# Filler matmuls on the PE around the norm transposes and in the late forgetting-attention steps

A Trainium2 kernel in raw Bass, reviewed for correctness before it was run.

## The reference

~~~python
import math
import jax, jax.numpy as jnp
from jax import lax
import numpy as np
D_MODEL = 1024
BATCH = 1
SEQ = 512
DEPTH = 2
CHUNK = 64
Q_BLOCK = 128
HEAD_DIM = 64
N_HEADS_DIFF = 4
DIFF_V_DIM = 2 * HEAD_DIM
N_HEADS_SB = 8
N_HEADS_FOX = 8
W_DIFF = N_HEADS_DIFF * DIFF_V_DIM
W_SB = N_HEADS_SB * HEAD_DIM
W_FOX = N_HEADS_FOX * HEAD_DIM
D_MIX = W_DIFF + W_SB + W_FOX
ROT_DIM = HEAD_DIM // 4
ROPE_THETA = 500000.0
NORM_EPS = 1e-6
IN_SPLITS = [W_DIFF, W_DIFF, W_DIFF, W_DIFF,
             W_SB, W_SB, W_SB, W_SB,
             W_FOX, W_FOX, W_FOX, W_FOX,
             N_HEADS_FOX]
D_IN = sum(IN_SPLITS)
def rms_norm(x, gain):
    xf = x.astype(jnp.float32)
    y = xf * lax.rsqrt(jnp.mean(xf * xf, axis=-1, keepdims=True) + NORM_EPS)
    return (y * gain.astype(jnp.float32)).astype(x.dtype)
def rope_tables(seq):
    pos = jnp.arange(seq, dtype=jnp.float32)
    inv_freq = ROPE_THETA ** (-jnp.arange(0, ROT_DIM, 2, dtype=jnp.float32) / ROT_DIM)
    ang = pos[:, None] * inv_freq[None, :]
    return jnp.cos(ang), jnp.sin(ang)
def apply_partial_rope(t, cos, sin):
    rot, rest = t[..., :ROT_DIM], t[..., ROT_DIM:]
    r1, r2 = rot[..., :ROT_DIM // 2], rot[..., ROT_DIM // 2:]
    rot = jnp.concatenate([r1 * cos - r2 * sin, r2 * cos + r1 * sin], axis=-1).astype(t.dtype)
    return jnp.concatenate([rot, rest], axis=-1)
def diff_attention(q, k, v, lam, lambda_init, sub_gain):
    seq = q.shape[3]
    scale = q.shape[-1] ** -0.5
    chunk_id = jnp.arange(seq) // CHUNK
    outs = []
    for i in range(seq // Q_BLOCK):
        q0, q1 = i * Q_BLOCK, (i + 1) * Q_BLOCK
        s = jnp.einsum('bhcqd,bhckd->bhcqk', q[:, :, :, q0:q1], k[:, :, :, :q1]).astype(jnp.float32) * scale
        allowed = chunk_id[:q1][None, :] <= chunk_id[q0:q1][:, None]
        p = jax.nn.softmax(jnp.where(allowed, s, -jnp.inf), axis=-1)
        w = p[:, :, 0] - lam * p[:, :, 1]
        outs.append(jnp.einsum('bhqk,bhkd->bhqd', w, v[:, :, :q1].astype(jnp.float32)))
    o = jnp.concatenate(outs, axis=2)
    return rms_norm(o, sub_gain) * (1.0 - lambda_init)
def stick_breaking_attention(q, k, v):
    seq = q.shape[2]
    scale = q.shape[-1] ** -0.5
    pos = jnp.arange(seq)
    outs = []
    for i in range(seq // Q_BLOCK):
        q0, q1 = i * Q_BLOCK, (i + 1) * Q_BLOCK
        z = jnp.einsum('bhqd,bhkd->bhqk', q[:, :, q0:q1], k[:, :, :q1]).astype(jnp.float32) * scale
        strict = pos[:q1][None, :] < pos[q0:q1][:, None]
        log_keep = jnp.where(strict, jax.nn.log_sigmoid(-z), 0.0)
        log_rest = lax.cumsum(log_keep, axis=3, reverse=True) - log_keep
        a = jnp.where(strict, jnp.exp(jax.nn.log_sigmoid(z) + log_rest), 0.0)
        outs.append(jnp.einsum('bhqk,bhkd->bhqd', a, v[:, :, :q1].astype(jnp.float32)))
    return jnp.concatenate(outs, axis=2)
def forgetting_attention(q, k, v, cum_log_f):
    seq = q.shape[2]
    scale = q.shape[-1] ** -0.5
    pos = jnp.arange(seq)
    outs = []
    for i in range(seq // Q_BLOCK):
        q0, q1 = i * Q_BLOCK, (i + 1) * Q_BLOCK
        logits = jnp.einsum('bhqd,bhkd->bhqk', q[:, :, q0:q1], k[:, :, :q1]).astype(jnp.float32) * scale
        logits = logits + cum_log_f[:, :, q0:q1, None] - cum_log_f[:, :, None, :q1]
        causal = pos[:q1][None, :] <= pos[q0:q1][:, None]
        p = jax.nn.softmax(jnp.where(causal, logits, -jnp.inf), axis=-1)
        outs.append(jnp.einsum('bhqk,bhkd->bhqd', p, v[:, :, :q1].astype(jnp.float32)))
    return jnp.concatenate(outs, axis=2)
def hybrid_layer(x, w_in, f_bias, lam_vec, subln, w_out, g_pre, g_post, layer_idx, cos, sin):
    b, s, _ = x.shape
    dt = x.dtype
    h = rms_norm(x, g_pre)
    p = h @ w_in
    split_at = np.cumsum(IN_SPLITS)[:-1].tolist()
    qa, ka, va, ga, qs, ks, vs, gs, qf, kf, vf, gf, ff = jnp.split(p, split_at, axis=-1)
    def heads(t, n, d):
        return t.reshape(b, s, n, d).transpose(0, 2, 1, 3)
    def merge(t):
        return t.transpose(0, 2, 1, 3).reshape(b, s, -1).astype(dt)
    qa = apply_partial_rope(qa.reshape(b, s, N_HEADS_DIFF, 2, HEAD_DIM).transpose(0, 2, 3, 1, 4), cos, sin)
    ka = apply_partial_rope(ka.reshape(b, s, N_HEADS_DIFF, 2, HEAD_DIM).transpose(0, 2, 3, 1, 4), cos, sin)
    lambda_init = 0.8 - 0.6 * math.exp(-0.3 * layer_idx)
    lv = lam_vec.astype(jnp.float32)
    lam = jnp.exp(jnp.sum(lv[0] * lv[1])) - jnp.exp(jnp.sum(lv[2] * lv[3])) + lambda_init
    ya = merge(diff_attention(qa, ka, heads(va, N_HEADS_DIFF, DIFF_V_DIM), lam, lambda_init, subln))
    ya = ya * jax.nn.silu(ga)
    yb = merge(stick_breaking_attention(heads(qs, N_HEADS_SB, HEAD_DIM), heads(ks, N_HEADS_SB, HEAD_DIM),
                                        heads(vs, N_HEADS_SB, HEAD_DIM)))
    yb = yb * jax.nn.silu(gs)
    log_f = jax.nn.log_sigmoid((ff + f_bias).astype(jnp.float32)).transpose(0, 2, 1)
    cum_log_f = jnp.cumsum(log_f, axis=-1)
    yc = merge(forgetting_attention(heads(qf, N_HEADS_FOX, HEAD_DIM), heads(kf, N_HEADS_FOX, HEAD_DIM),
                                    heads(vf, N_HEADS_FOX, HEAD_DIM), cum_log_f))
    yc = yc * jax.nn.silu(gf)
    y = jnp.concatenate([ya, yb, yc], axis=-1) @ w_out
    return x + rms_norm(y, g_post)
def first_inputs(seed: int = 0) -> dict:
    key = jax.random.key(seed)
    ks = jax.random.split(key, 8)
    x = jax.random.normal(ks[0], (BATCH, SEQ, D_MODEL), jnp.float32)
    w_in = jax.random.normal(ks[1], (DEPTH, D_MODEL, D_IN), jnp.float32) * D_MODEL ** -0.5
    forget_bias = jax.random.uniform(ks[2], (DEPTH, N_HEADS_FOX), jnp.float32, minval=1.0, maxval=4.0)
    diff_lambda = 0.1 * jax.random.normal(ks[3], (DEPTH, 4, HEAD_DIM), jnp.float32)
    diff_subln = 1.0 + 0.02 * jax.random.normal(ks[4], (DEPTH, DIFF_V_DIM), jnp.float32)
    w_out = jax.random.normal(ks[5], (DEPTH, D_MIX, D_MODEL), jnp.float32) * D_MIX ** -0.5
    pre_norm = 1.0 + 0.02 * jax.random.normal(ks[6], (DEPTH, D_MODEL), jnp.float32)
    post_norm = 1.0 + 0.02 * jax.random.normal(ks[7], (DEPTH, D_MODEL), jnp.float32)
    return {"x": x, "w_in": w_in, "forget_bias": forget_bias, "diff_lambda": diff_lambda,
            "diff_subln": diff_subln, "w_out": w_out, "pre_norm": pre_norm, "post_norm": post_norm}
def first_block(x, w_in, forget_bias, diff_lambda, diff_subln, w_out, pre_norm, post_norm):
    cos, sin = rope_tables(x.shape[1])
    for l in range(DEPTH):
        x = hybrid_layer(x, w_in[l], forget_bias[l], diff_lambda[l], diff_subln[l], w_out[l],
                         pre_norm[l], post_norm[l], l, cos, sin)
    return x
DEPTH_2 = 1
D_RNN = 1024
N_LRU_BLOCKS = 16
LRU_BLOCK = D_RNN // N_LRU_BLOCKS
CONV_WIDTH = 4
LRU_C = 8.0
ATTN_GROUPS = ((128, 1), (512, 4), (2048, 16))
N_GROUPS = len(ATTN_GROUPS)
HEADS_PER_GROUP = 4
HEAD_DIM_2 = 128
ATTN_WIDTH = N_GROUPS * HEADS_PER_GROUP * HEAD_DIM_2
ATTN_OUT_WIDTH = HEADS_PER_GROUP * HEAD_DIM_2
ROPE_DIM = HEAD_DIM_2 // 4
N_BRANCHES = 2
D_FF = ((8 * D_MODEL // 3 + 255) // 256) * 256
IN_WIDTH = 2 * D_RNN + 3 * ATTN_WIDTH + N_BRANCHES * D_MODEL
EPS = 1e-6
NEG = -1e30
def rms_norm_2(x, g):
    xf = x.astype(jnp.float32)
    y = xf * lax.rsqrt(jnp.mean(xf * xf, axis=-1, keepdims=True) + EPS)
    return (y * g.astype(jnp.float32)).astype(x.dtype)
def causal_depthwise_conv(x, w, b):
    y = lax.conv_general_dilated(
        x, w[:, None, :].astype(x.dtype), window_strides=(1,),
        padding=((CONV_WIDTH - 1, 0),), dimension_numbers=('NWC', 'WIO', 'NWC'),
        feature_group_count=x.shape[-1])
    return y + b.astype(x.dtype)
def rg_lru(x, w_rg, b_rg, w_ig, b_ig, lam):
    B, S, _ = x.shape
    xf = x.astype(jnp.float32)
    xb = xf.reshape(B, S, N_LRU_BLOCKS, LRU_BLOCK)
    r = jax.nn.sigmoid(jnp.einsum('bsnc,ncd->bsnd', xb, w_rg.astype(jnp.float32)).reshape(B, S, D_RNN) + b_rg.astype(jnp.float32))
    i = jax.nn.sigmoid(jnp.einsum('bsnc,ncd->bsnd', xb, w_ig.astype(jnp.float32)).reshape(B, S, D_RNN) + b_ig.astype(jnp.float32))
    log_a = -LRU_C * r * jax.nn.softplus(-lam.astype(jnp.float32))
    a = jnp.exp(log_a)
    mult = jnp.sqrt(-jnp.expm1(2.0 * log_a))
    mult = jnp.where(jnp.arange(S)[None, :, None] == 0, 1.0, mult)
    u = mult * (i * xf)
    def combine(left, right):
        a1, b1 = left
        a2, b2 = right
        return a1 * a2, a2 * b1 + b2
    _, h = lax.associative_scan(combine, (a, u), axis=1)
    return h.astype(x.dtype)
def partial_rope(t, cos, sin):
    half = ROPE_DIM // 2
    t1 = t[..., :half]
    t2 = t[..., half:ROPE_DIM]
    return jnp.concatenate([t1 * cos - t2 * sin, t2 * cos + t1 * sin, t[..., ROPE_DIM:]], axis=-1)
def dilated_window_attention(q, k, v, window, dilation):
    B, S, H, Dh = q.shape
    w_sub = window // dilation
    L = -(-S // dilation)
    nb = -(-L // Q_BLOCK)
    Lp = nb * Q_BLOCK
    pad = Lp * dilation - S
    def to_blocks(t):
        t = jnp.pad(t.astype(jnp.float32), ((0, 0), (0, pad), (0, 0), (0, 0)))
        t = t.reshape(B, Lp, dilation, H, Dh).transpose(0, 2, 1, 3, 4)
        return t.reshape(B, dilation, nb, Q_BLOCK, H, Dh)
    def with_prev(t):
        prev = jnp.pad(t[:, :, :-1], ((0, 0), (0, 0), (1, 0), (0, 0), (0, 0), (0, 0)))
        return jnp.concatenate([prev, t], axis=3)
    qb = to_blocks(q)
    kb = with_prev(to_blocks(k))
    vb = with_prev(to_blocks(v))
    qi = jnp.arange(Q_BLOCK)[:, None]
    kj = jnp.arange(2 * Q_BLOCK)[None, :]
    diff = qi + Q_BLOCK - kj
    band = (diff >= 0) & (diff <= w_sub)
    has_prev = (jnp.arange(nb)[:, None, None] > 0) | (kj[None] >= Q_BLOCK)
    mask = band[None] & has_prev
    s = jnp.einsum('brnqhc,brnkhc->brnhqk', qb, kb)
    s = jnp.where(mask[None, None, :, None], s, NEG)
    m = jnp.max(s, axis=-1, keepdims=True)
    p = jnp.exp(s - m)
    den = jnp.sum(p, axis=-1, keepdims=True)
    o = jnp.einsum('brnhqk,brnkhc->brnqhc', p, vb) / jnp.swapaxes(den, 3, 4)
    lse = jnp.swapaxes((m + jnp.log(den))[..., 0], 3, 4)
    o = o.reshape(B, dilation, Lp, H, Dh).transpose(0, 2, 1, 3, 4).reshape(B, Lp * dilation, H, Dh)[:, :S]
    lse = lse.reshape(B, dilation, Lp, H).transpose(0, 2, 1, 3).reshape(B, Lp * dilation, H)[:, :S]
    return o, lse
def second_inputs(seed: int = 0) -> dict:
    key = jax.random.key(seed)
    ks = jax.random.split(key, 24)
    f32 = jnp.float32
    def nrm(k, shape, fan_in):
        return jax.random.normal(k, shape, f32) * (fan_in ** -0.5)
    def gain(k):
        return 1.0 + 0.02 * jax.random.normal(k, (DEPTH_2, D_MODEL), f32)
    x = jax.random.normal(ks[0], (BATCH, SEQ, D_MODEL), f32)
    offset = jax.random.randint(ks[1], (BATCH, 1), 0, 4096, dtype=jnp.int32)
    positions = offset + jnp.arange(SEQ, dtype=jnp.int32)[None, :]
    u = jax.random.uniform(ks[2], (DEPTH_2, D_RNN), f32, 0.9, 0.999)
    a_base = u ** (1.0 / LRU_C)
    lru_lambda = jnp.log(a_base) - jnp.log1p(-a_base)
    return {
        "x": x,
        "positions": positions,
        "pre_mix_norm": gain(ks[3]),
        "w_in": nrm(ks[4], (DEPTH_2, D_MODEL, IN_WIDTH), D_MODEL),
        "conv_w": nrm(ks[5], (DEPTH_2, CONV_WIDTH, D_RNN), CONV_WIDTH),
        "conv_b": 0.01 * jax.random.normal(ks[6], (DEPTH_2, D_RNN), f32),
        "w_rg": nrm(ks[7], (DEPTH_2, N_LRU_BLOCKS, LRU_BLOCK, LRU_BLOCK), LRU_BLOCK),
        "b_rg": 0.01 * jax.random.normal(ks[8], (DEPTH_2, D_RNN), f32),
        "w_ig": nrm(ks[9], (DEPTH_2, N_LRU_BLOCKS, LRU_BLOCK, LRU_BLOCK), LRU_BLOCK),
        "b_ig": 0.01 * jax.random.normal(ks[10], (DEPTH_2, D_RNN), f32),
        "lru_lambda": lru_lambda,
        "w_lru_proj": nrm(ks[11], (DEPTH_2, D_RNN, D_MODEL), D_RNN),
        "w_attn_proj": nrm(ks[12], (DEPTH_2, ATTN_OUT_WIDTH, D_MODEL), ATTN_OUT_WIDTH),
        "w_out": nrm(ks[13], (DEPTH_2, D_MODEL, D_MODEL), D_MODEL),
        "post_mix_norm": gain(ks[14]),
        "pre_ffn_norm": gain(ks[15]),
        "w_ffn_gate": nrm(ks[16], (DEPTH_2, D_MODEL, D_FF), D_MODEL),
        "w_ffn_up": nrm(ks[17], (DEPTH_2, D_MODEL, D_FF), D_MODEL),
        "w_ffn_down": nrm(ks[18], (DEPTH_2, D_FF, D_MODEL), D_FF),
        "post_ffn_norm": gain(ks[19]),
    }
def second_block(x, positions, pre_mix_norm, w_in, conv_w, conv_b, w_rg, b_rg, w_ig, b_ig,
              lru_lambda, w_lru_proj, w_attn_proj, w_out, post_mix_norm, pre_ffn_norm,
              w_ffn_gate, w_ffn_up, w_ffn_down, post_ffn_norm):
    B, S, _ = x.shape
    dt = x.dtype
    inv_freq = ROPE_THETA ** (-jnp.arange(0, ROPE_DIM, 2, dtype=jnp.float32) / ROPE_DIM)
    ang = positions.astype(jnp.float32)[..., None] * inv_freq
    cos = jnp.cos(ang)[:, :, None, :].astype(dt)
    sin = jnp.sin(ang)[:, :, None, :].astype(dt)
    split_at = np.cumsum([D_RNN, D_RNN, ATTN_WIDTH, ATTN_WIDTH, ATTN_WIDTH]).tolist()
    for l in range(DEPTH_2):
        h = rms_norm_2(x, pre_mix_norm[l])
        proj = h @ w_in[l].astype(dt)
        xr, gr, q, k, v, gates = jnp.split(proj, split_at, axis=-1)
        xr = causal_depthwise_conv(xr, conv_w[l], conv_b[l])
        xr = rg_lru(xr, w_rg[l], b_rg[l], w_ig[l], b_ig[l], lru_lambda[l])
        y_lru = (xr * jax.nn.gelu(gr)) @ w_lru_proj[l].astype(dt)
        q = q.reshape(B, S, N_GROUPS, HEADS_PER_GROUP, HEAD_DIM_2)
        k = k.reshape(B, S, N_GROUPS, HEADS_PER_GROUP, HEAD_DIM_2)
        v = v.reshape(B, S, N_GROUPS, HEADS_PER_GROUP, HEAD_DIM_2)
        q = partial_rope(q, cos[:, :, None], sin[:, :, None]) * (HEAD_DIM_2 ** -0.5)
        k = partial_rope(k, cos[:, :, None], sin[:, :, None])
        outs, lses = [], []
        for g, (window, dilation) in enumerate(ATTN_GROUPS):
            o_g, lse_g = dilated_window_attention(q[:, :, g], k[:, :, g], v[:, :, g], window, dilation)
            outs.append(o_g)
            lses.append(lse_g)
        o = jnp.stack(outs, axis=2)
        wts = jax.nn.softmax(jnp.stack(lses, axis=2), axis=2)
        o = jnp.sum(wts[..., None] * o, axis=2).reshape(B, S, ATTN_OUT_WIDTH).astype(dt)
        y_attn = o @ w_attn_proj[l].astype(dt)
        g_lru, g_attn = jnp.split(jax.nn.sigmoid(gates), N_BRANCHES, axis=-1)
        mix = (g_lru * y_lru + g_attn * y_attn) @ w_out[l].astype(dt)
        x = x + rms_norm_2(mix, post_mix_norm[l])
        h = rms_norm_2(x, pre_ffn_norm[l])
        f = (jax.nn.silu(h @ w_ffn_gate[l].astype(dt)) * (h @ w_ffn_up[l].astype(dt))) @ w_ffn_down[l].astype(dt)
        x = x + rms_norm_2(f, post_ffn_norm[l])
    return x
def setup_inputs(seed=0):
    out = dict(first_inputs(seed))
    for name, value in second_inputs(seed + 1).items():
        if name != "x":
            out[name + "_2"] = value
    return out
def reference(
    x, w_in, forget_bias, diff_lambda, diff_subln, w_out, pre_norm, post_norm, positions_2,
    pre_mix_norm_2, w_in_2, conv_w_2, conv_b_2, w_rg_2, b_rg_2, w_ig_2, b_ig_2, lru_lambda_2,
    w_lru_proj_2, w_attn_proj_2, w_out_2, post_mix_norm_2, pre_ffn_norm_2, w_ffn_gate_2,
    w_ffn_up_2, w_ffn_down_2, post_ffn_norm_2,
):
    x = first_block(
        x, w_in, forget_bias, diff_lambda, diff_subln, w_out, pre_norm, post_norm,
    )
    return second_block(
        x, positions_2, pre_mix_norm_2, w_in_2, conv_w_2, conv_b_2, w_rg_2, b_rg_2, w_ig_2,
        b_ig_2, lru_lambda_2, w_lru_proj_2, w_attn_proj_2, w_out_2, post_mix_norm_2,
        pre_ffn_norm_2, w_ffn_gate_2, w_ffn_up_2, w_ffn_down_2, post_ffn_norm_2,
    )
_drawn_inputs = setup_inputs
def setup_inputs(seed=0):
    import zlib
    import numpy as np
    out = dict(_drawn_inputs(seed))
    spreads = {}
    factors = {'diff_subln': 2.907,
     'pre_mix_norm_2': 3.445,
     'b_rg_2': 38.574,
     'b_ig_2': 27.355,
     'post_mix_norm_2': 5.13,
     'pre_ffn_norm_2': 12.353,
     'post_ffn_norm_2': 55.121,
     'conv_b_2': 4.478}
    for name, (base, spread) in spreads.items():
        noise = np.random.default_rng([zlib.crc32(name.encode()), seed]).standard_normal(out[name].shape)
        drawn = base * np.exp(spread * noise) if base else spread * noise
        out[name] = __import__('jax').numpy.asarray(drawn.astype(out[name].dtype))
    for name, factor in factors.items():
        out[name] = (out[name] * factor).astype(out[name].dtype)
    return out
~~~

## The kernel before

This version passed the check below.

Parts that the change does not touch are left out, as marked.

~~~python
import math
import numpy as np
import concourse.bass as bass
from concourse import mybir
S, D, P = 512, 1024, 128
TT, DC = S // P, D // P
DEPTH, HD = 2, 64
KINDS = ("diff", "sb", "fox")
ROT1, ROT2 = 16, 32
H2, G2 = 4, 3
D_FF = 2816
FC = D_FF // P
NEG = -1e30
EPS = 1e-6
BC = 2
COLS = 512
RING = 4
LAM_INIT = [0.8 - 0.6 * math.exp(-0.3 * l) for l in range(DEPTH)]
HEADS_AT = {"diff": (10, 13, 16, 18), "sb": (11, 13, 16, 18), "fox": (12, 14, 16, 18), "dil": (8, 13, 17, 18)}
ATT_STEPS = 19
NORM_CHUNKS = (range(DC // 2), range(DC // 2, DC))
S0, S1, BT, BO = 4, 5, 6, 7
MASKS = ("causal", "strict", "chunk", "prev", "mod4d", "mod4", "mod16d", "mod16")
def plan():
# ... lines 25 to 121 left out
    maps = 0
    def take(key, bank, signal=True):
        use[key] = (bank, used[bank], full[bank] + 1 if signal else None)
        used[bank] += 1
# ... lines 126 to 191 left out
STEPS, GROUPS, BLOCKS, USE, MARKS = plan()
NB = len(BLOCKS)
def build(nc, x, wstream, w_ff, f_bias, lam_vec, subln, gains, post_gains, masks, ident_in, sel_in, rope1, positions,
          inv_freq, conv_w, conv_b, w_gates, b_gates, lru_lambda, x_spill, out):
    f32, f32r, bf16, i32 = mybir.dt.float32, mybir.dt.float32r, mybir.dt.bfloat16, mybir.dt.int32
    ALU, ACT, AX = mybir.AluOpType, mybir.ActivationFunctionType, mybir.AxisListType
# ... lines 198 to 240 left out
    PAD = 4
# ... lines 242 to 278 left out
    bank = [nc.alloc_psum_tensor(f"bank{i}", [P, S], f32) for i in range(8)]
    s_high_done = nc.alloc_semaphore("high_done")
    s_low_done = nc.alloc_semaphore("low_done")
    s_block_used = nc.alloc_semaphore("block_used")
    s_consts = nc.alloc_semaphore("consts")
    s_first = nc.alloc_semaphore("first")
    s_dve_step = nc.alloc_semaphore("dve_step")
    s_act_step = nc.alloc_semaphore("act_step")
    s_rows_max = nc.alloc_semaphore("rows_max")
    s_sticks = nc.alloc_semaphore("sticks")
    s_qk_high = nc.alloc_semaphore("qk_high")
    s_v_high = nc.alloc_semaphore("v_high")
    s_p_high = nc.alloc_semaphore("p_high")
    s_soft = nc.alloc_semaphore("soft")
    s_pv_done = nc.alloc_semaphore("pv_done")
    s_rms = nc.alloc_semaphore("rms")
    s_y_high = nc.alloc_semaphore("y_high")
    s_y_low = nc.alloc_semaphore("y_low")
    x_in = [nc.alloc_semaphore(f"x_in{t}") for t in range(TT)]
    s_x_new = nc.alloc_semaphore("x_new")
    s_h_scale = nc.alloc_semaphore("h_scale")
    s_h_rows = nc.alloc_semaphore("h_rows")
    s_norm_high = nc.alloc_semaphore("norm_high")
    s_gain_in = nc.alloc_semaphore("gain_in")
    s_roped = nc.alloc_semaphore("roped")
    s_ff_split = nc.alloc_semaphore("ff_split")
    s_ff_log = nc.alloc_semaphore("ff_log")
    s_ck_ready = nc.alloc_semaphore("ck_ready")
    s_lam_dots = nc.alloc_semaphore("lam_dots")
    s_lam_exp = nc.alloc_semaphore("lam_exp")
    s_spilled = nc.alloc_semaphore("spilled")
    s_wg_in = nc.alloc_semaphore("wg_in")
    s_conv_done = nc.alloc_semaphore("conv_done")
    s_ix_done = nc.alloc_semaphore("ix_done")
    s_exp_done = nc.alloc_semaphore("exp_done")
    s_am_done = nc.alloc_semaphore("am_done")
    s_mult_done = nc.alloc_semaphore("mult_done")
    s_lru_val = nc.alloc_semaphore("lru_val")
    s_lru_high = nc.alloc_semaphore("lru_high")
    s_lru_low = nc.alloc_semaphore("lru_low")
    s_lam_log = nc.alloc_semaphore("lam_log")
    s_lam8_ready = nc.alloc_semaphore("lam8_ready")
    s_ang_ready = nc.alloc_semaphore("ang_ready")
    s_sin_done = nc.alloc_semaphore("sin_done")
    s_mix_high = nc.alloc_semaphore("mix_high")
    s_mix_low = nc.alloc_semaphore("mix_low")
    s_hid_val = nc.alloc_semaphore("hid_val")
    s_hid_high = nc.alloc_semaphore("hid_high")
    s_hid_low = nc.alloc_semaphore("hid_low")
    s_x_back = nc.alloc_semaphore("x_back")
    s_stored = nc.alloc_semaphore("stored")
    s_y_scale = nc.alloc_semaphore("y_scale")
    s_setup = nc.alloc_semaphore("setup")
    loaded = [nc.alloc_semaphore(f"loaded{i}") for i in range(RING)]
    bank_full = [nc.alloc_semaphore(f"bank_full{i}") for i in range(8)]
    bank_free = [nc.alloc_semaphore(f"bank_free{i}") for i in range(8)]
    def full(key):
        return bank_full[USE[key][0]], USE[key][2]
    def drained(key):
        return bank_free[USE[key][0]], USE[key][1] + 1
    def earlier(key):
# ... lines 340 to 344 left out
    def bank_of(key):
        return bank[USE[key][0]]
    def freed(key):
        return bank_free[USE[key][0]]
    def filled(key):
        return bank_full[USE[key][0]]
    def group(tag, **m):
        return next(g for g in GROUPS if g["tag"] == tag and all(g.get(k) == v for k, v in m.items()))
    def group_drained(g):
        return [drained(("dense", g["index"], j)) for j in range(4)]
    def group_turned(g):
        return [drained(("rope", g["index"], j)) for j in range(4)]
    def geometry(kind, a, i):
        first = max(i - 1, 0) if kind == "dil" and a == 0 else 0
        return first, i + 1 - first
    def mask_of(kind, a, i, kb):
        if kind == "dil":
            if a == 0:
                return "causal" if kb == i else "prev"
            return ("mod4", "mod16")[a - 1] + ("d" if kb == i else "")
        return {"diff": "chunk", "sb": "strict", "fox": "causal"}[kind] if kb == i else None
    def row_tile(kind, n):
        return n % 4 if kind == "dil" else 3 - n % 4
    def p_slot(kind, n, a):
        return (n % 2) * (3 if kind == "dil" else 2) + a
    def operand(g):
        if g["tag"] == "o" or (g["tag"] == "mix" and g["which"] == 1):
            return y_hl
        if g["tag"] == "mix":
            return lru_hl
        return hid_hl if g["tag"] == "down" else act_hl
    LAST = [group("o", l=l, ki=len(KINDS) - 1, m=1)["index"] for l in range(DEPTH)]
    LAST += [group("o2", m=1)["index"], group("down", m=1)["index"]]
    AFTER_NORM = {("qk", 0, 0, 0): 0, ("qk", 1, 0, 0): 1, ("xr", 0, 0, 0): 2, ("ffn", 0, 0, 0): 3}
    def values_before(gi):
# ... lines 380 to 385 left out
    def prev_kind(l, kind):
        order = [(i, k) for i in range(DEPTH) for k in KINDS]
        return order[order.index((l, kind)) - 1]
    def norm_blocks(i):
        n = 0
# ... lines 391 to 394 left out
    def o_end(l, kind):
        order = [(i, k) for i in range(DEPTH) for k in KINDS] + [(2, "dil")]
        pl, pk = order[order.index((l, kind)) - 1]
        g = group("o", l=pl, kind=pk, m=1)
        return g["first"] + g["n"]
    def ready(pe, l, kind, m=0):
        if kind == "dil":
            for g in range(G2):
                for done_tile in group_turned(group("q2", g=g)):
                    pe.wait_ge(*done_tile)
                for done_tile in group_turned(group("k2", g=g)):
                    pe.wait_ge(*done_tile)
            return
        for done_tile in (group_turned if kind == "diff" else group_drained)(group("qk", l=l, kind=kind, m=m)):
            pe.wait_ge(*done_tile)
        if kind == "fox":
            pe.wait_ge(s_ck_ready, l + 1)
    def values_ready(pe, l, kind):
        for v in ([group("v2", g=g) for g in range(G2)] if kind == "dil" else [group("v", l=l, kind=kind)]):
            for done_tile in group_drained(v):
                pe.wait_ge(*done_tile)
    FIRST = [(ident, ident_in), (g_pre, gains)]
    CONSTS = [(mask_b, masks), (sel, sel_in), (wff, w_ff),
# ... lines 418 to 421 left out
    with nc.Block() as block:
# ... lines 423 to 460 left out
        def _(pe):
            def three(out_ap, hi, lo, feat, start, stop):
                (wh, wl), (ah, al) = hi, lo
                if feat:
                    pe.matmul(out_ap, wh, ah, start=start, stop=False)
                    pe.matmul(out_ap, wh, al, start=False, stop=False)
                    return pe.matmul(out_ap, wl, ah, start=False, stop=stop)
                pe.matmul(out_ap, ah, wh, start=start, stop=False)
                pe.matmul(out_ap, ah, wl, start=False, stop=False)
                return pe.matmul(out_ap, al, wh, start=False, stop=stop)
            def product(b, gi, k, tiles):
                g = GROUPS[gi]
                A, w = operand(g), w_hl[:, b % RING]
                if tiles[0] == 0:
                    last = (k + 1) * BC
                    if g["tag"] == "o":
                        pe.wait_ge(s_y_low, MARKS["y_low", (g["l"], g["kind"], last - 1)])
                    if g["tag"] == "mix":
                        if g["which"] == 0:
                            pe.wait_ge(s_lru_low, last)
                        else:
                            pe.wait_ge(*drained(("Y", 2, "dil", last - 1)))
                    if g["tag"] == "o2":
                        pe.wait_ge(s_mix_low, last)
                    if g["tag"] == "down":
                        pe.wait_ge(s_hid_low, last)
                if tiles[0] == 0 and (g["tag"], g.get("l", 0), g.get("ki", 0), g.get("m", 0)) in AFTER_NORM:
                    for c in range(k * BC, (k + 1) * BC):
                        pe.wait_ge(*drained(("norm", AFTER_NORM[g["tag"], g.get("l", 0), g.get("ki", 0), g.get("m", 0)], c)))
                if tiles[0] == 0:
                    pe.wait_ge(s_low_done, b + 1)
                for j in tiles:
                    if k == 0:
                        if earlier(("dense", gi, j))[1] > 0:
                            pe.wait_ge(*earlier(("dense", gi, j)))
                    js = slice(j * P, (j + 1) * P)
                    for cc in range(BC):
                        c, feat = k * BC + cc, g["orient"] == "feat"
                        ws, as_ = (js, slice(None)) if feat else (slice(None), js)
                        mm = three(bank[j][:, :], (w[:, 0, cc, ws], w[:, 1, cc, ws]),
                                   (A[:, c, 0, as_], A[:, c, 1, as_]), feat,
                                   start=(c == 0), stop=(c == g["n"] * BC - 1))
                    if k == g["n"] - 1 and j < 3:
                        mm.then_inc(filled(("dense", gi, j)), 1)
                if tiles[-1] == 3:
                    mm.then_inc(s_block_used, 1)
            def norm_turn(i, part):
                for c in NORM_CHUNKS[part]:
                    if earlier(("norm", i, c))[1] > 0:
                        pe.wait_ge(*earlier(("norm", i, c)))
                for t in range(TT):
                    if part == 0:
                        pe.wait_ge(s_h_rows, i * TT + t + 1)
                    for c in NORM_CHUNKS[part]:
                        tr = pe.matmul(bank_of(("norm", i, c))[:, t * P:(t + 1) * P], x_res[:, t, c * P:(c + 1) * P],
                                       diag[:, t, :], start=True, stop=True)
                        if t == TT - 1:
                            tr.then_inc(filled(("norm", i, c)), 1)
            def forget(l):
                if earlier(("ff", l))[1] > 0:
                    pe.wait_ge(*earlier(("ff", l)))
                to = bank_of(("ff", l))
                pe.wait_ge(s_ff_split, l + 1)
                for c in range(DC):
                    mm = three(to[0:8, :], (wff_hl[:, 0, c], wff_hl[:, 1, c]), (act_hl[:, c, 0, :], act_hl[:, c, 1, :]),
                               True, start=(c == 0), stop=(c == DC - 1))
                mm.then_inc(filled(("ff", l)), 1)
            def rope_turn(gi, nth):
                pe.wait_ge(s_roped, nth)
                if nth == 1:
                    pe.wait_ge(s_first, 16 * len(FIRST))
                for j in range(4):
                    if earlier(("rope", gi, j))[1] > 0:
                        pe.wait_ge(*earlier(("rope", gi, j)))
                    to = bank_of(("rope", gi, j))
                    for t in range(TT):
                        tr = pe.transpose(to[:, t * P:(t + 1) * P], tok_tmp[:, t, j * P:(j + 1) * P], ident[:, :])
                    tr.then_inc(filled(("rope", gi, j)), 1)
            def scores(l, kind, n):
                p, i = n // 4, row_tile(kind, n)
                for a in unit_maps(kind):
                    first, nb = geometry(kind, a, i)
                    if earlier(("S", l, kind, n, a))[1] > 0:
                        pe.wait_ge(*earlier(("S", l, kind, n, a)))
                    to = bank_of(("S", l, kind, n, a))
                    rows, keys = slice(i * P, (i + 1) * P), slice(first * P, (first + nb) * P)
                    if kind == "dil":
                        pe.matmul(to[:, 0:nb * P], q2[:, a * H2 + p, rows], k2[:, a * H2 + p, keys], start=True, stop=False)
                    else:
                        pe.matmul(to[:, 0:nb * P], q_dup[:, p, a, rows], k_hl[:, p, a, keys], start=True, stop=False)
                        pe.matmul(to[:, 0:nb * P], q_low[:, p, a, rows], k_hl[:, p, a, keys], start=False, stop=False)
                    if kind == "fox":
                        pe.matmul(to[:, 0:nb * P], sel_r[:, 2 * p + a:2 * p + a + 1].broadcast_to([P, P]), ck[:, 0:nb * P],
                                  start=False, stop=False)
                    masked = [kb for kb in range(first, first + nb) if mask_of(kind, a, i, kb)]
                    for kb in masked:
                        cols = slice((kb - first) * P, (kb - first + 1) * P)
                        mm = pe.matmul(to[:, cols], mask_b[:, len(MASKS), :],
                                       mask_b[:, MASKS.index(mask_of(kind, a, i, kb)), :],
                                       start=False, stop=(kb == masked[-1]))
                    mm.then_inc(filled(("S", l, kind, n, a)), 1)
            def turn(l, kind, n, a):
                _, nb = geometry(kind, a, row_tile(kind, n))
                if earlier(("T", l, kind, n, a))[1] > 0:
                    pe.wait_ge(*earlier(("T", l, kind, n, a)))
                to = bank_of(("T", l, kind, n, a))
                pe.wait_ge(*drained(("S", l, kind, n, 1 if kind == "diff" else a)))
                for kb in range(nb):
                    tr = pe.transpose(to[:, kb * P:(kb + 1) * P],
                                      probs[:, p_slot(kind, n, a), kb * P:(kb + 1) * P], ident[:, :])
                tr.then_inc(filled(("T", l, kind, n, a)), 1)
            def values(l, kind, n):
# ... lines 573 to 576 left out
                for a in value_maps(kind):
                    first, nb = geometry(kind, a, i)
                    pe.wait_ge(*drained(("T", l, kind, n, a)))
                    slot = USE["map", l, kind, n, a] % 3
                    for kb in range(nb):
                        keys = slice(kb * P, (kb + 1) * P)
                        if kind in ("sb", "fox"):
                            v, o = vhl[:, kb, 2 * p + a], to[:, a * P:(a + 1) * P]
                            pe.matmul(o, pt_hl[:, slot, 0, keys], v.rearrange("p h d -> p (h d)"),
# ... lines 586 to 593 left out
                    mm.then_inc(s_pv_done, 1)
            def heads_turn(l, kind, p):
                if earlier(("Y", l, kind, p))[1] > 0:
                    pe.wait_ge(*earlier(("Y", l, kind, p)))
                to = bank_of(("Y", l, kind, p))
                pe.wait_ge(*drained(("O", l, kind, 4 * p + 3)))
                for i in range(TT):
                    tr = pe.transpose(to[:, i * P:(i + 1) * P], y_tok[:, p, i, :], ident[:, :])
                tr.then_inc(filled(("Y", l, kind, p)), 1)
            def gates(c):
                if c == 0:
                    pe.wait_ge(s_wg_in, 16)
                pe.wait_ge(s_conv_done, c + 1)
                for w, name in enumerate("ri"):
                    if earlier((name, c))[1] > 0:
                        pe.wait_ge(*earlier((name, c)))
                    to = bank_of((name, c))
                    pe.matmul(to[:, :], wg[:, w * DC + c, :], xc[:, c, :], start=True, stop=True)\
                        .then_inc(filled((name, c)), 1)
            ropes = 0
            for st in STEPS:
                if st[0] == "block":
                    product(*st[1:])
                elif st[0] == "normturn":
                    norm_turn(*st[1:])
                elif st[0] == "forget":
                    forget(st[1])
                elif st[0] == "ropeturn":
                    ropes += 1
                    rope_turn(st[1], ropes)
                    if ropes == 1:
                        pe.wait_ge(s_consts, 16 * len(CONSTS))
                elif st[:2] == ("lru", "decide"):
                    gates(st[2])
                elif st[0] == "att":
                    _, l, kind, n, part = st
                    if part == 0:
                        if n == 0:
                            ready(pe, l, kind)
                        if n == 2:
                            values_ready(pe, l, kind)
                        if n == 8 and kind != "dil":
                            ready(pe, l, kind, 1)
                        if n < 16:
                            scores(l, kind, n)
                        if 0 <= n - 1 < 16:
                            turn(l, kind, n - 1, 0)
                        if 0 <= n - 2 < 16:
                            values(l, kind, n - 2)
                    else:
                        if 0 <= n - 1 < 16:
                            for a in value_maps(kind)[1:]:
                                turn(l, kind, n - 1, a)
                        if n in HEADS_AT[kind]:
                            heads_turn(l, kind, HEADS_AT[kind].index(n))
        @block.scalar
        def _(act):
            step = [0]
            def link(ins):
                step[0] += 1
                ins.then_inc(s_act_step, 1)
                act.wait_ge(s_act_step, step[0])
            def high(b):
                if b >= NB:
                    return
                act.wait_ge(loaded[b % RING], 16 * (b // RING + 1))
                nc.scalar.activation(w_hl[:, b % RING, 0].rearrange("p c n -> p (c n)"), w_raw[:, b % RING, :],
                                     ACT.Copy).then_inc(s_high_done, 1)
            def row_scale(src, t, at_, first=None):
                lo = 0 if first is None else D // 2
                link(nc.scalar.activation(probs[:, 0:2, :].rearrange("p a s -> p (a s)")[:, lo:D], src[:, t, lo:D],
                                          ACT.Square, accum_out=stat[:, at_ + t:at_ + t + 1]))
                link(nc.scalar.activation(stat[:, at_ + 4 + t:at_ + 5 + t], stat[:, at_ + t:at_ + t + 1], ACT.Ln,
                                          bias=eps[:, 0:1] if first is None else first, scale=1.0 / D))
                return nc.scalar.activation(stat[:, at_ + 8 + t:at_ + 9 + t], stat[:, at_ + 4 + t:at_ + 5 + t],
                                            ACT.Exp, scale=-0.5)
            def norm_row(i, t):
                if i == 0:
                    act.wait_ge(x_in[t], 16)
                else:
                    act.wait_ge(s_x_new, (i - 1) * TT + t + 1)
                row_scale(x_res, t, 0).then_inc(s_h_scale, 1)
            def norm(i):
                if i == 0:
                    act.preload_act_table_set("natural_log_exp_and_others")
                    act.wait_ge(s_setup, 1)
                    for t in range(TT):
                        norm_row(0, t)
                    act.wait_ge(s_first, 16 * len(FIRST))
                act.dma_start(g_post[:, :], post_gains[i:i + 1, :].partition_broadcast(P)).then_inc(s_gain_in, 16)
                if i > 0:
                    act.wait_ge(s_block_used, norm_blocks(i))
            def norm_high(i, part):
                for c in NORM_CHUNKS[part]:
                    act.wait_ge(*full(("norm", i, c)))
                    nc.scalar.activation(act_hl[:, c, 0, :], bank_of(("norm", i, c))[:, :], ACT.Copy,
                                         scale=g_pre[:, i, c:c + 1]).then_inc(s_norm_high, 1)
            def forget(l):
                act.wait_ge(*drained(("ff", l)))
                link(nc.scalar.activation(ff_log, ff_in, ACT.Abs))
                link(nc.scalar.activation(ff_log, ff_log, ACT.Exp, scale=-1.0))
# ... lines 695 to 697 left out
            def drain(gi):
                g = GROUPS[gi]
                tag = g["tag"]
                if tag in ("o", "mix", "o2", "down"):
                    return
                if tag == "v" and g["kind"] == "fox":
                    act.wait_ge(s_pv_done, values_before(gi))
                if tag == "v" and g["kind"] == "sb" and g["l"] > 0:
                    act.wait_ge(s_spilled, 16)
                if tag in ("qk", "q2", "k2") and g["orient"] == "tok":
                    before = [x["index"] for x in GROUPS[:gi] if x["orient"] == "tok" and x["tag"] in ("qk", "q2", "k2")]
                    if before:
                        act.wait_ge(*full(("rope", before[-1], 3)))
                if tag == "g" and (g["l"], g["ki"]) != (0, 0):
                    act.wait_ge(s_y_low, MARKS["y_low", prev_kind(g["l"], g["kind"]) + (3,)])
                for j in range(4):
                    act.wait_ge(*tile_full(gi, j))
                    ps = bank[j]
                    done = freed(("dense", gi, j))
                    if tag in ("qk", "q2", "k2") and g["orient"] == "tok":
                        nc.scalar.activation(tok_tmp[:, j, :], ps[:, :], ACT.Copy).then_inc(done, 1)
                    elif tag == "qk":
                        qk_high(g, j, ps)
# ... lines 721 to 723 left out
                    elif tag == "v":
                        nc.scalar.activation(vv[:, j, :], ps[:, :], ACT.Copy).then_inc(done, 1)
                    elif tag == "v2":
                        nc.scalar.activation(v2[:, j, g["g"] * COLS:(g["g"] + 1) * COLS], ps[:, :], ACT.Copy).then_inc(done, 1)
                    elif tag == "g":
                        nc.scalar.activation(gate[:, j, :], ps[:, :], ACT.Silu).then_inc(done, 1)
                    elif tag == "xr":
                        nc.scalar.activation(xpad[:, 4 * g["m"] + j, PAD:], ps[:, :], ACT.Copy).then_inc(done, 1)
                    elif tag == "gr":
                        nc.scalar.activation(gelu[:, 4 * g["m"] + j, :], ps[:, :], ACT.Gelu_apprx_tanh).then_inc(done, 1)
                    elif tag == "gate" and g["which"] == 0:
                        if j == 0:
                            act.wait_ge(s_spilled, 32)
                        nc.scalar.activation(mix[:, 4 * g["m"] + j, :], ps[:, :], ACT.Sigmoid).then_inc(done, 1)
                    elif tag == "gate":
                        if j == 0:
                            act.wait_ge(s_pv_done, values_before(gi))
                        nc.scalar.activation(sig[:, 4 * g["m"] + j, :], ps[:, :], ACT.Sigmoid).then_inc(done, 1)
                    elif tag == "ffn" and j < 2:
                        n = 2 * g["m"] + j
                        if n - 1 > 0:
                            act.wait_ge(s_hid_val, n - 1)
                        nc.scalar.activation(probs[:, j, :], ps[:, :], ACT.Silu).then_inc(done, 1)
                    elif tag == "ffn":
                        n = 2 * g["m"] + j - 2
# ... lines 749 to 796 left out
            def turned(l, kind, n, a):
# ... lines 798 to 802 left out
                ps = bank_of(("T", l, kind, n, a))[:, 0:nb * P]
                if kind in ("sb", "fox"):
                    nc.scalar.activation(pt_hl[:, m % 3, 0, 0:nb * P], ps, ACT.Copy).then_inc(s_p_high, 1)
                    return
                nc.scalar.activation(probs_t[:, m % 3, 0:nb * P], ps, ACT.Copy).then_inc(freed(("T", l, kind, n, a)), 1)
            def row_rms(l, n):
                act.wait_ge(s_pv_done, USE["map", l, "diff", n, 0] + 1)
                link(nc.scalar.activation(y_sq[:, :], bank[BO][:, 0:P], ACT.Square, accum_out=stat[:, 16:17]))
                link(nc.scalar.activation(stat[:, 17:18], stat[:, 16:17], ACT.Ln, bias=eps[:, 0:1], scale=1.0 / P))
                nc.scalar.activation(stat[:, 18 + n % 2:19 + n % 2], stat[:, 17:18], ACT.Exp, scale=-0.5)\
                    .then_inc(s_rms, 1)
            def heads(l, kind, p):
# ... lines 815 to 818 left out
                else:
                    act.wait_ge(*drained(("Y", l, kind, p)))
                    src = y_tmp[:, :]
                if p == 0 and (l, kind) != (0, KINDS[0]):
                    act.wait_ge(s_block_used, o_end(l, kind))
                nc.scalar.activation(y_hl[:, p, 0, :], src, ACT.Copy).then_inc(s_y_high, 1)
            def lru(part, c):
# ... lines 826 to 838 left out
                elif part == "decay":
                    act.wait_ge(*drained(("r", c)))
                    if c == 0:
                        act.wait_ge(s_lam8_ready, 1)
# ... lines 843 to 852 left out
            def first_half(i):
# ... lines 854 to 857 left out
                for t in range(TT):
                    act.wait_ge(*drained(("dense", LAST[i] - 1, t)))
                    link(nc.scalar.activation(probs[:, 0, :], y[:, t, 0:D // 2], ACT.Square,
                                              accum_out=stat[:, 40 + t:41 + t]))
                link(nc.scalar.activation(stat[:, 44:48], stat[:, 40:44], ACT.Identity, bias=eps[:, 0:1], scale=1.0 / D))
            def post(i):
# ... lines 864 to 866 left out
                for t in range(TT):
                    act.wait_ge(*drained(("dense", LAST[i], t)))
                    row_scale(y, t, 20, stat[:, 44 + t:45 + t]).then_inc(s_y_scale, 1)
                    if i < 3 and t > 0:
# ... lines 871 to 873 left out
            for st in STEPS:
# ... lines 875 to 916 left out
                elif st[0] == "xback":
                    act.wait_ge(s_pv_done, USE["map", st[1], "fox", 15, 1] + 1)
                    src = x_spill if st[1] else x.rearrange("b (t p) d -> p (b t) d", p=P)
                    act.dma_start(x_res[:, :, :], src).then_inc(s_x_back, 16)
# ... lines 921 to 925 left out
                elif st[0] == "mixsplit":
                    for c in range(4 * st[1], 4 * st[1] + 4):
                        act.wait_ge(*drained(("dense", group("mix", m=st[1], which=1)["index"], c % 4)))
                        nc.scalar.activation(act_hl[:, c, 0, :], mix[:, c, :], ACT.Copy).then_inc(s_mix_high, 1)
                elif st[0] == "post":
                    post(st[1])
        @block.vector
        def _(dve):
# ... lines 934 to 975 left out
            def forget(l):
# ... lines 977 to 982 left out
                dve.wait_ge(s_ff_log, l + 1)
                dve.wait_ge(*drained(("ff", l)))
                link(nc.vector.scalar_tensor_tensor(out=ff_in, in0=ff_in, scalar=0.0, in1=ff_log,
                                                    op0=ALU.min, op1=ALU.subtract))
# ... lines 987 to 992 left out
            def drain(gi, tiles=range(4)):
# ... lines 994 to 1008 left out
                for j in tiles:
# ... lines 1010 to 1014 left out
                    if tag == "o":
                        dst = y_acc[:, j, g["m"] * COLS:(g["m"] + 1) * COLS]
                        if g["ki"] == 0:
                            nc.vector.tensor_copy(dst, ps[:, :]).then_inc(done, 1)
                        else:
                            dve.wait_ge(*drained(("dense", group("o", l=g["l"], ki=g["ki"] - 1, m=g["m"])["index"], j)))
                            nc.vector.tensor_tensor(dst, ps[:, :], dst, ALU.add).then_inc(done, 1)
                    elif tag == "o2":
                        nc.vector.tensor_copy(y_acc[:, j, g["m"] * COLS:(g["m"] + 1) * COLS], ps[:, :]).then_inc(done, 1)
                    elif tag == "down":
                        nc.vector.tensor_copy(y_ffn[:, j, g["m"] * COLS:(g["m"] + 1) * COLS], ps[:, :]).then_inc(done, 1)
                    elif tag == "mix":
                        gates = group("gate", m=g["m"], which=g["which"])["index"]
                        dve.wait_ge(*drained(("dense", gates, j)))
                        dst = mix[:, 4 * g["m"] + j, :]
                        if g["which"] == 0:
                            nc.vector.tensor_tensor(dst, ps[:, :], dst, ALU.mult).then_inc(done, 1)
                        else:
                            link(nc.vector.tensor_tensor(y_tmp[:, :], ps[:, :], sig[:, 4 * g["m"] + j, :], ALU.mult))
                            nc.vector.tensor_tensor(dst, dst, y_tmp[:, :], ALU.add).then_inc(done, 1)
                            dve.wait_ge(*drained(("dense", gi, j)))
                    elif tag == "ffn":
                        n = 2 * g["m"] + j - 2
                        dve.wait_ge(*drained(("dense", gi, j - 2)))
                        if n - 1 > 0:
                            dve.wait_ge(s_hid_low, n - 1)
# ... lines 1041 to 1046 left out
            def qk_low(g, j, key):
                p, heads_ = 2 * g["m"] + j // 2, (slice(0, HD), slice(HD, P))
                dve.wait_ge(s_qk_high, MARKS["qk_high", (g["index"], j)])
                ps = bank_of(key)
                for a, rows in enumerate(heads_):
# ... lines 1052 to 1063 left out
            def rope(gi, nth):
                g = GROUPS[gi]
                for t in range(TT):
                    dve.wait_ge(*drained(("dense", gi, t)))
                if g["tag"] in ("q2", "k2"):
                    dve.wait_ge(s_sin_done, 1)
# ... lines 1070 to 1106 left out
            def inverses(l, kind, n):
                par = n % 2
                if kind == "diff":
                    dve.wait_ge(*drained(("S", l, kind, n, 0)))
                    dve.wait_ge(s_soft, MARKS["soft", (l, kind, n, 1)])
                else:
                    for a in unit_maps(kind):
                        dve.wait_ge(*drained(("S", l, kind, n, a)))
                if kind == "dil":
                    link(nc.vector.tensor_reduce(stat[:, 36:37], sums[:, par, 0:3], AX.X, ALU.add))
# ... lines 1117 to 1126 left out
            def turned(l, kind, n, a):
# ... lines 1128 to 1131 left out
                if kind in ("sb", "fox"):
                    dve.wait_ge(s_p_high, MARKS["p_high", (l, kind, n, a)])
                    nc.vector.tensor_tensor(pt_hl[:, m % 3, 1, 0:nb * P], ps, pt_hl[:, m % 3, 0, 0:nb * P].bitcast(f32),
                                            ALU.subtract).then_inc(done, 1)
                    return
                dve.wait_ge(*full(("T", l, kind, n, a)))
                if m > 2:
                    dve.wait_ge(s_pv_done, m - 2)
                nc.vector.tensor_copy(probs_t[:, m % 3, 0:nb * P], ps).then_inc(done, 1)
            def outputs(l, kind, n):
                p, i = n // 4, row_tile(kind, n)
# ... lines 1143 to 1146 left out
                if kind == "diff":
                    dve.wait_ge(s_rms, MARKS["rms", (l, kind, n)])
                    nc.vector.tensor_scalar(dst, o[:, 0:P], stat[:, 18 + n % 2:19 + n % 2], None, ALU.mult).then_inc(done, 1)
                    return
                if kind == "dil":
                    nc.vector.tensor_scalar(dst, o[:, 0:P], rinv[:, n % 4, 0:1], None, ALU.mult).then_inc(done, 1)
                    return
                passes = o[:, 0:2 * P].rearrange("p (a h d) -> p a d h", a=2, h=2)
                heads_ = dst.rearrange("p (a d) -> p a d", a=2)
                if kind == "sb":
                    nc.vector.tensor_reduce(heads_, passes, AX.X, ALU.add).then_inc(done, 1)
                    return
                both = o[:, 2 * P:3 * P].rearrange("p (a d) -> p a d", a=2)
                link(nc.vector.tensor_reduce(both, passes, AX.X, ALU.add))
                nc.vector.tensor_tensor(heads_, both, rinv[:, n % 4, 0:2].unsqueeze(2).broadcast_to([P, 2, HD]), ALU.mult)\
                    .then_inc(done, 1)
            def heads(l, kind, p):
                dve.wait_ge(*full(("Y", l, kind, p)))
# ... lines 1165 to 1176 left out
                dve.wait_ge(s_y_high, MARKS["y_high", (l, kind, p)])
                dve.wait_ge(*drained(("Y", l, kind, p)))
                nc.vector.tensor_tensor(y_hl[:, p, 1, :], y_tmp[:, :], y_hl[:, p, 0, :].bitcast(f32), ALU.subtract)\
                    .then_inc(s_y_low, 1)
# ... lines 1181 to 1196 left out
            def lru(part, c):
                if part == "decide":
# ... lines 1199 to 1207 left out
                    if c + 1 < DC and c + 1 != DC // 2:
                        convolve(c + 1)
                    dve.wait_ge(*drained(("i", c)))
                    nc.vector.tensor_tensor(xc[:, c, :], probs[:, 4 + c % 2, :], xc[:, c, :], ALU.mult).then_inc(s_ix_done, 1)
                elif part == "decay":
# ... lines 1213 to 1233 left out
            def angles():
# ... lines 1235 to 1251 left out
                PI = 3.1415925
# ... lines 1253 to 1323 left out
def kernel(**inputs):
# ... lines 1325 to 1407 left out
    for name, v in given.items():
        given[name] = v = np.ascontiguousarray(v)
        args[name] = nc.dram_tensor(name, v.shape, mybir.dt.from_np(v.dtype), kind="ExternalInput").ap()
    args["x_spill"] = nc.dram_tensor("x_spill", (P, TT, D), mybir.dt.float32, kind="Internal").ap()
    args["out"] = nc.dram_tensor("out", (1, S, D), mybir.dt.float32, kind="ExternalOutput").ap()
# ... lines 1413 to 1415 left out
~~~

## The change

The change keeps the PE array active where it would otherwise idle, so that its clock does not fall back to half rate. A helper `keep_busy` waits until a given dense tile has left bank 0, then issues matmuls from `act_hl[:, 0, 0]` into `bank[0]` and discards the result. It runs before, between and after the part-0 norm transposes of norms 1 to 3, and in both halves of forgetting-attention steps 13 to 17. No output should change.

~~~diff
--- before.py
+++ after.py
@@ -503,20 +503,30 @@
                     if k == g["n"] - 1 and j < 3:
                         mm.then_inc(filled(("dense", gi, j)), 1)
                 if tiles[-1] == 3:
                     mm.then_inc(s_block_used, 1)
+            def keep_busy(done, n):
+                pe.wait_ge(*drained(done))
+                for _ in range(n):
+                    pe.matmul(bank[0][:, :], act_hl[:, 0, 0, 0:P], act_hl[:, 0, 0, :], start=True, stop=True)
             def norm_turn(i, part):
+                if i > 0 and part == 0:
+                    keep_busy(("dense", LAST[i - 1], 0), 10)
                 for c in NORM_CHUNKS[part]:
                     if earlier(("norm", i, c))[1] > 0:
                         pe.wait_ge(*earlier(("norm", i, c)))
                 for t in range(TT):
+                    if part == 0 and i > 0 and t > 0:
+                        keep_busy(("dense", LAST[i - 1], 0), 5)
                     if part == 0:
                         pe.wait_ge(s_h_rows, i * TT + t + 1)
                     for c in NORM_CHUNKS[part]:
                         tr = pe.matmul(bank_of(("norm", i, c))[:, t * P:(t + 1) * P], x_res[:, t, c * P:(c + 1) * P],
                                        diag[:, t, :], start=True, stop=True)
                         if t == TT - 1:
                             tr.then_inc(filled(("norm", i, c)), 1)
+                if i > 0 and part == 0:
+                    keep_busy(("dense", LAST[i - 1], 0), 4)
             def forget(l):
                 if earlier(("ff", l))[1] > 0:
                     pe.wait_ge(*earlier(("ff", l)))
                 to = bank_of(("ff", l))
@@ -635,13 +645,17 @@
                         if n == 8 and kind != "dil":
                             ready(pe, l, kind, 1)
                         if n < 16:
                             scores(l, kind, n)
+                        if kind == "fox" and 13 <= n < 18:
+                            keep_busy(("dense", group("g", l=l, kind=kind)["index"], 0), 4)
                         if 0 <= n - 1 < 16:
                             turn(l, kind, n - 1, 0)
                         if 0 <= n - 2 < 16:
                             values(l, kind, n - 2)
                     else:
+                        if kind == "fox" and 13 <= n < 18:
+                            keep_busy(("dense", group("g", l=l, kind=kind)["index"], 0), 4)
                         if 0 <= n - 1 < 16:
                             for a in value_maps(kind)[1:]:
                                 turn(l, kind, n - 1, a)
                         if n in HEADS_AT[kind]:
~~~

## The check

The check is the build for the chip, then a run in the instruction-level simulator with its race detector on. The run must end, and the outputs must be finite and agree with the reference within bounds. The ways it can end:

A. it passes
B. a data race: two accesses to the same memory (SBUF, PSUM or DRAM) that nothing orders, a PSUM bank conflict among them
C. a semaphore race: a wait that different increments can meet, or an increment or clear that is not ordered with a wait and can change what the wait sees
D. deadlock or hang: instructions wait on each other for ever, whether the build finds the cycle, the simulator stops, or the run times out
E. NaN or inf turns up in an output or on the way
F. wrong values: finite, but they differ from the reference by more than the check allows
G. a read of memory that was never written or still holds another tile's data, or an access out of bounds
H. the build refuses the kernel: no space, an operand or instruction that the hardware rules do not allow, or a check of the builder such as low-precision accumulation
I. the chip stops the program with an error

## The review, before the run

Each filler matmul has two footprints. It writes all 512 columns of `bank[0]` and reads all of `act_hl[:, 0, 0, :]`. The helper's only wait is `pe.wait_ge(*drained(done))`. That wait protects the bank; nothing in the helper protects the SBUF operand.

**act_hl around the norm (least trusted).** ACT rewrites this operand in `norm_high(i, part)`. For c = 0 it waits on `full(("norm", i, c))`, then writes `act_hl[:, c, 0, :]`. The semaphore is raised by `tr.then_inc(filled(("norm", i, c)), 1)` at t = 3.

- The 10 fillers before the loop, and the 5 before each of t = 1, 2, 3, precede that increment in PE order. Matmuls complete in order, so these reads finish before ACT is released. They are safe.
- The last call, `keep_busy(("dense", LAST[i - 1], 0), 4)`, comes after the whole t loop. By then the c = 0 increment belongs to an earlier PE instruction.

After that increment PE still has the transposes for c = 1, 2, 3 at t = 3, then four fillers reading `act_hl[:, 0, 0, 0:P]` and `act_hl[:, 0, 0, :]`. ACT may start writing the same 512 columns as soon as c = 0 is full.

The fillers' wait concerns the old dense drain and was met long before, so it does not put them after ACT's write. ACT waits on nothing PE signals after the fillers, so its write is not put after their reads either. `act.wait_ge(s_block_used, norm_blocks(i))` counts only earlier product blocks, and the fillers carry no increment.

The read and the write are therefore unordered for i = 1, 2 and 3. They should also meet in time. An ACT pass over 512 PSUM columns takes about 0.57 µs by the Trainium skill's VectorE page (172 + 512 cycles at 1.2 GHz). PE issues three short transposes and then 4 × 512 columns after the same increment. The filler result is discarded, so values would survive, but a race detector objects to the access pair itself.

**bank[0] around the norm.** `drained(("dense", LAST[i - 1], 0))` covers the last projection tile and all earlier uses of that bank. Later dense writes to bank 0 are PE writes with `start=True`, in program order. If norm part 0 had a chunk in bank 0, the fillers between t values would destroy columns already transposed. The bank assignment in `plan()` is not shown. Norm part 1 in bank 0 would be harmless, as PE writes it afterwards.

**bank[0] in forgetting attention.** The wait is on tile 0 of the fox gate group. Scores, transposes and outputs appear to use banks 4 to 7 (`S0, S1, BT, BO`). Two schedule facts are hidden: whether the sb `o` group follows the fox `g` group, and whether a fox `o` block starts before step 18. The first would race with the DVE drain; the second would overwrite a partial sum. The chosen gate group suggests nothing dense runs in that window, but the shown code does not prove it.

**act_hl in attention.** The operand was written by the preceding norm. Its next visible rewrite is the following norm, released only by later PE transposes. This is safe barring a hidden alias.

**Deadlock.** Fox heads begin at n = 12 and need the gate, so its drain should precede n = 13 in ACT order. The norm wait concerns a drain that the post-norm already needs.

**Counts.** Fillers increment nothing, so `bank_full`, `bank_free` and `s_block_used` counts stay unchanged.

**Shapes and dtype.** A [128,128] stationary and a [128,512] moving operand give [128,512], one full bank. The same tensor already serves as both operand kinds in `three`.

**Uninitialised reads and numerics.** Norm 0 is excluded by `i > 0` and attention follows norm 0, so `act_hl` is written first. Nothing reads the filler sums.

Chances: A 5%, B 88%, C 1%, D 2%, E 0.5%, F 2%, G 0.5%, H 0.5%, I 0.5%.

Forecast: B.

## The result

The version failed with a data race.

~~~text
RaceCondition: Single-core race (core 0)
WRITE(act_hl_51) without proper synchronization with prior op READ(act_hl_51) which is PE instruction #2541, but this WRITE is only synchronized with PE instructions through #2534.
Prior Instruction I-3405 :  PE Matmult out=[dt.float32@bank0_set:[[512, 128], [1, 512]]] in=[dt.float32r@act_hl_51_set:[[8192, 128], [1, 512]], dt.float32r@act_hl_51_set:[[8192, 128], [1, 128]]] start_tensor_calc=True stop_tensor_calc=True tile_size=(128, 128) tile_position=(0, 0) 
Current Instruction I-12572 : ACT Activation wait:S[bank_full4]>=54 out=[dt.float32r@act_hl_51_set:[[8192, 128], [1, 512]]] in=[dt.float32@bank4_set:[[512, 128], [1, 512]], 0, dt.float32@g_pre_88_set+8:[[32, 128], [1, 1]], 0] func=ActivationFunctionType.Copy  update:S[norm_high]++1
~~~

## The repair

A later version passed the same check. Against the failing version:

~~~diff
--- before.py
+++ after.py
@@ -501,19 +501,20 @@
                                    (A[:, c, 0, as_], A[:, c, 1, as_]), feat,
                                    start=(c == 0), stop=(c == g["n"] * BC - 1))
                     if k == g["n"] - 1 and j < 3:
                         mm.then_inc(filled(("dense", gi, j)), 1)
                 if tiles[-1] == 3:
                     mm.then_inc(s_block_used, 1)
             def keep_busy(done, n):
                 pe.wait_ge(*drained(done))
                 for _ in range(n):
-                    pe.matmul(bank[0][:, :], act_hl[:, 0, 0, 0:P], act_hl[:, 0, 0, :], start=True, stop=True)
+                    pe.matmul(bank[0][:, :], mask_b[:, len(MASKS), :], mask_b[:, 0:4, :].rearrange("p a n -> p (a n)"),
+                              start=True, stop=True)
             def norm_turn(i, part):
                 if i > 0 and part == 0:
                     keep_busy(("dense", LAST[i - 1], 0), 10)
                 for c in NORM_CHUNKS[part]:
                     if earlier(("norm", i, c))[1] > 0:
                         pe.wait_ge(*earlier(("norm", i, c)))
                 for t in range(TT):
                     if part == 0 and i > 0 and t > 0:
                         keep_busy(("dense", LAST[i - 1], 0), 5)
~~~

## Why

The fault is a write-after-read on `act_hl` between PE and ACT. Three places make it.

- `keep_busy` reads `act_hl[:, 0, 0, 0:P]` and `act_hl[:, 0, 0, :]` in every filler.
- The last new lines of `norm_turn` call `keep_busy(("dense", LAST[i - 1], 0), 4)` after the whole t loop.
- `norm_high(i, part)` on ACT waits on `full(("norm", i, c))`, then writes `act_hl[:, c, 0, :]`.

The report can be matched to one trip. ACT's output is `act_hl_51_set` with no offset, so c = 0 in the high plane. The scale operand is `g_pre_88_set+8` with a row step of 32 elements. With four norms of DC = 8 chunks, `g_pre[:, i, c:c+1]` at element 8 is i = 1, c = 0. That is the first norm for which `if i > 0 and part == 0` holds.

The semaphore that releases ACT, `bank_full4`, is raised by `tr.then_inc(filled(("norm", i, c)), 1)` at t = 3, c = 0. PE then still issues the t = 3 matmuls for c = 1, 2 and 3 and the four fillers, seven instructions in all. The tool puts the gap at #2541 against #2534, which is also seven. Counting matmuls only, #2534 is the c = 0 increment, #2535 to #2537 are c = 1 to 3, and #2538 to #2541 are the fillers. The cited read is then the fourth filler. Its printed operands, 512 and 128 columns of `act_hl_51_set` into `bank0_set`, agree.

Nothing closes the gap. The filler's `pe.wait_ge(*drained(done))` refers to the earlier drain of bank 0, and so orders the filler's PSUM write. The fillers increment nothing that ACT could wait for.

Before the change, no line of `norm_turn` read `act_hl`, and that version passed the check. The fillers before the loop and before t = 1, 2 and 3 precede the increment in PE order, so they are covered.

The repair replaces both filler operands. The stationary operand becomes `mask_b[:, len(MASKS), :]`. The moving operand becomes `mask_b[:, 0:4, :].rearrange("p a n -> p (a n)")`, which is 4 × 128 = 512 columns, so the shape of the result is unchanged.

`mask_b` is loaded once, through `CONSTS`, and no line shown writes it again. PE waits for that load with `pe.wait_ge(s_consts, 16 * len(CONSTS))` after the first rope turn, and `scores` relies on the same wait. The pair of conflicting accesses no longer exists, so this cures the race and does not merely hide it.

The call sites, the counts 10, 5 and 4 and the bank 0 wait are the same in the passing version. They were not at fault in themselves. The pass also shows that the fillers' use of `bank[0]` agrees with this schedule.

Not settled: one report is printed. The same code makes the same exposure for i = 2 and i = 3, but no run shows it. Whether the two accesses overlapped in simulated time is not shown either. The effect of the fillers on the PE clock was not measured here.

## On a chip

Wrong output on a chip is unlikely from the code shown: the write to `act_hl` is not disturbed by a read, and no line shown uses the filler sums in `bank[0]` before a matmul with `start=True` replaces them. The Trainium skill's PSUM page says that such a first matmul overwrites what it writes. The engines would be just as unordered there, but no chip run is shown.

## The review in hindsight

The review was right, and one step decided it. It split the fillers by their place relative to `tr.then_inc(filled(("norm", i, c)), 1)` at t = 3. It then noted that only the last call, `keep_busy(("dense", LAST[i - 1], 0), 4)`, lies after the increment that frees ACT. Its list of what PE still issues, "the transposes for c = 1, 2, 3 at t = 3, then four fillers", gives the seven instructions that follow the tool's #2534, up to and including #2541.

It also saw that the helper's wait protects the bank and not the SBUF operand.

The statement that the two accesses "should also meet in time" was an estimate which the report neither confirms nor needs. The suspicions about `bank[0]` were left open because the schedule and bank assignment are not shown. The later passing run, with the same call sites, closes them.

## What to carry to other kernels

A filler instruction whose result is thrown away still reads its operands. When one is added, find the writers of each operand before and after it. Check that the filler comes after a wait for the earlier write, and that the semaphore releasing the later writer is raised once the filler has completed. A wait that makes the output bank free need not order anything about the inputs. A constant that is loaded once and never rewritten has no later writer to race with, which is what the repaired version uses; the filler must still come after the wait for that load, and its output bank must still be free.
